# A change to a kernel

A Trainium2 kernel in Tile. Each change is traced through the code before it is run; then its result is given, and at the end why.

## The inputs

From the reference program:

~~~python
D_MODEL = 1024
BATCH = 1
SEQ = 256
DEPTH = 2
CHUNK = 64
Q_BLOCK = 128
MEM_LEN = 256
GMLP_BLOCK = 128
A_GROUPS = 4
A_CH = 128
A_WIDTH = A_GROUPS * A_CH
B_HEADS = 4
B_HEAD_DIM = 128
B_WIDTH = B_HEADS * B_HEAD_DIM
C_HEADS = 4
C_QK_DIM = 64
C_V_DIM = 2 * C_QK_DIM
C_WIDTH = C_HEADS * C_V_DIM
D_GROUPS = 8
D_WIDTH = 512
CONV_W = 3
EVEN_IN = 2 * A_WIDTH + 3 * B_WIDTH + B_HEADS
ODD_IN = 2 * (2 * C_HEADS * C_QK_DIM) + C_WIDTH + 3 * D_WIDTH
EVEN_MIX = A_WIDTH + B_WIDTH
ODD_MIX = C_WIDTH + D_WIDTH
M_HEADS = 4
M_HEAD_DIM = D_MODEL // M_HEADS
D_FF = 2816
N_EXPERTS = 8
TOP_K = 2
D_FF_EXPERT = 3584
REL_BUCKETS = 32
REL_MAX_DIST = 128
EPS = 1e-6
N_EVEN = (DEPTH + 1) // 2
N_ODD = DEPTH // 2
kernel_name = 'hybrid_streaming_encoder_gmlp_fox_diffattn_shortconv_moe'
~~~

The reference program's inputs, by name, type and shape:

~~~text
x: float32 [1, 256, 1024]
mem: float32 [1, 256, 1024]
norm_mix: float32 [2, 1024]
norm_mem_q: float32 [2, 1024]
norm_mem_kv: float32 [2, 1024]
norm_ffn: float32 [2, 1024]
norm_final: float32 [1024]
even_w_in: float32 [1, 1024, 2564]
fox_b_f: float32 [1, 4]
gmlp_v_gain: float32 [1, 512]
gmlp_w_s: float32 [1, 4, 128, 128]
gmlp_b_s: float32 [1, 4, 128]
even_w_out: float32 [1, 1024, 1024]
odd_w_in: float32 [1, 1024, 3072]
diff_lambda_q1: float32 [1, 64]
diff_lambda_k1: float32 [1, 64]
diff_lambda_q2: float32 [1, 64]
diff_lambda_k2: float32 [1, 64]
diff_subln_gain: float32 [1, 512]
conv_w: float32 [1, 3, 512]
odd_w_out: float32 [1, 1024, 1024]
rel_bias: float32 [32, 4]
mem_w_q: float32 [2, 1024, 1024]
mem_w_kv: float32 [2, 1024, 2048]
mem_w_o: float32 [2, 1024, 1024]
ffn_w_gate: float32 [1, 1024, 2816]
ffn_w_up: float32 [1, 1024, 2816]
ffn_w_down: float32 [1, 2816, 1024]
router_w: float32 [1, 1024, 8]
moe_w_gate: float32 [1, 8, 1024, 3584]
moe_w_up: float32 [1, 8, 1024, 3584]
moe_w_down: float32 [1, 8, 3584, 1024]
~~~

## The kernel

This version passes the check below. Parts that the changes do not touch are left out, as marked.

~~~python
import math
from contextlib import ExitStack
import numpy as np
import concourse.bass as bass
import concourse.tile as tile
from concourse import mybir
from concourse.masks import make_identity
from concourse._compat import with_exitstack
F32 = mybir.dt.float32
F32R = mybir.dt.float32r
I32 = mybir.dt.int32
AF = mybir.ActivationFunctionType
OP = mybir.AluOpType
AX = mybir.AxisListType
PSUM = bass.MemoryType.PSUM
DRAM = bass.MemoryType.DRAM
P = 128
D = 1024
KT = D // P
S = 256
EPS = 1e-6
NEG = -1.0e30
H = 4
# ... lines 24 to 32 stand in the diff
LAM_INIT = 0.8 - 0.6 * math.exp(-0.3)
GELU_C = 2.0 * math.sqrt(2.0 / math.pi)
def rel_onehot():
    m = np.zeros((32, 512), np.float32)
    for i in range(512):
        rel = i - 255
        n = abs(rel)
        if n < 8:
            b = n
        else:
            b = 7 + sum(n >= t for t in (8, 12, 16, 23, 32, 46, 64, 91))
# ... lines 44 to 46 left out
def trunk_kernel(ctx: ExitStack, tc: tile.TileContext, io, out, stop=None):
    nc = tc.nc
    cp = ctx.enter_context(tc.tile_pool(name="const", bufs=1))
    xp = ctx.enter_context(tc.tile_pool(name="resid", bufs=1))
    rawp = ctx.enter_context(tc.tile_pool(name="raw", bufs=2))
    wp = ctx.enter_context(tc.tile_pool(name="wsplit", bufs=3))
    catp = ctx.enter_context(tc.tile_pool(name="cat", bufs=1))
    dp = ctx.enter_context(tc.tile_pool(name="dram", bufs=1, space=DRAM))
    psum = ctx.enter_context(ExitStack())
    mmp = psum.enter_context(tc.tile_pool(name="mm", bufs=2, space=PSUM))
    trp = psum.enter_context(tc.tile_pool(name="tr", bufs=2, space=PSUM))
    accp = psum.enter_context(tc.tile_pool(name="acc", bufs=4, space=PSUM))
    x = [xp.tile([P, D], F32, tag=f"x{t}", name=f"x{t}") for t in range(2)]
    ident = cp.tile([P, P], F32, tag="ident", name="ident")
    make_identity(nc, ident)
# ... lines 62 to 65 left out
    pools = {"raw": [(rawp, "raw")], "w": [wp], "split": WSPLIT}
    cnt = {"raw": 0, "w": 0}
    gate = []
    chain = {}
    def behind(*names):
        st = ExitStack()
        for nm in names:
            st.enter_context(tc.issue_after(chain[nm].ins))
        return st
    def pick(kind):
        lst = pools[kind]
        p = lst[cnt[kind] % len(lst)]
        cnt[kind] += 1
        return p
    def load_raw(src, a, b, parts=1):
        p, tag = pick("raw")
        r = p.tile([P, a, b], F32, tag=tag, name="raw")
        m = a // parts
        for i in range(parts):
            with behind(*gate):
                chain["dma"] = nc.sync.dma_start(r[:, i * m:(i + 1) * m, :], src[:, i * m:(i + 1) * m, :])
            gate.clear()
        return r
    def load_w(src, a, b, parts=1):
        r = load_raw(src, a, b, parts)
        p = pick("w")
        wh = p.tile([P, a, b], F32R, tag="wh", name="wh")
        wl = p.tile([P, a, b], F32R, tag="wl", name="wl")
        rf, hf, lf = (v.rearrange("p a b -> p (a b)") for v in (r, wh, wl))
        n = a * b // parts
        for part in range(parts):
            for i, c0, c1 in pools["split"]:
                sl = slice(part * n + c0 * n // 8, part * n + c1 * n // 8)
                if i == 0:
                    chain["wh"] = nc.scalar.activation(hf[:, sl], rf[:, sl], AF.Copy)
                elif i == 1:
                    chain["wl"] = nc.vector.tensor_sub(lf[:, sl], rf[:, sl], hf[:, sl].bitcast(F32))
                else:
                    nc.gpsimd.tensor_sub(lf[:, sl], rf[:, sl], hf[:, sl].bitcast(F32))
        return wh, wl
    def split_to(hi, lo, src):
        return (nc.scalar.activation(hi, src, AF.Copy),
                nc.vector.tensor_sub(lo, src, hi.bitcast(F32)))
    def mm3(jobs, w_left, first, last, bank=False):
        with ExitStack() as st:
            for i, (ps, ah, al, bh, bl) in enumerate(jobs):
                f = first and (i == 0 if bank else all(j[0] is not ps for j in jobs[:i]))
                mm = nc.tensor.matmul(ps, ah, bh, start=f, stop=False, skip_group_check=bank)
                if bank and i == 0:
                    st.enter_context(tc.issue_after(mm.ins))
                nc.tensor.matmul(ps, *((ah, bl) if w_left else (al, bh)), start=False, stop=False, skip_group_check=bank)
            for i, (ps, ah, al, bh, bl) in enumerate(jobs):
                e = last and all(j[0] is not ps for j in jobs[i + 1:])
                mm = nc.tensor.matmul(ps, *((al, bh) if w_left else (ah, bl)), start=False, stop=e, skip_group_check=bank)
        return mm
    def rstd_of(ss, n, w=1, out=None, eps=EPS):
        ms = sm.tile([P, w], F32, tag="ms", name="ms")
        nc.vector.tensor_scalar(ms, ss, 1.0 / n, eps, op0=OP.mult, op1=OP.add)
        rs = sm.tile([P, w], F32, tag="rs", name="rs") if out is None else out
        chain["Pool"] = nc.gpsimd.tensor_tensor(rs, ms, mhalf[:, :w], op=OP.pow)
        return rs
    def norm_rows(xt, g, dst):
        ss = sm.tile([P, 2], F32, tag="ss", name="ss")
        lo, hi = slice(0, D // 2), slice(D // 2, D)
        nc.scalar.activation(dst[:, lo], xt[:, lo], AF.Square, accum_out=ss[:, 0:1])
        nc.vector.tensor_scalar(ss[:, 0:1], ss[:, 0:1], 1.0 / D, EPS, op0=OP.mult, op1=OP.add)
        nc.scalar.activation(dst[:, hi], xt[:, hi], AF.Square, accum_out=ss[:, 1:2])
        rs = rstd_of(ss[:, 1:2], D, eps=ss[:, 0:1])
        for i, sl in enumerate((lo, hi)):
            chain["norm"] = nc.vector.scalar_tensor_tensor(dst[:, sl], xt[:, sl], rs, g[i] if type(g) is list else g[:, sl], op0=OP.mult, op1=OP.mult)
        return ss
    def out_proj(cat, w, order, hook=None):
        ch, cl = cat
        acc = [[accp.tile([P, 512], F32, tag="acc", name="acc") for _ in range(2)] for _ in range(2)]
        def step(i, t, w2):
            wh, wl = w2
            for n in range(2):
                mm3([(acc[t][n], ch[:, order[i] * 2 + k, t * P:(t + 1) * P], cl[:, order[i] * 2 + k, t * P:(t + 1) * P],
                      wh[:, k, n * 512:(n + 1) * 512], wl[:, k, n * 512:(n + 1) * 512])
                     for k in range(2)], False, i == 0, i == 3)
        def piece(i):
            return load_w(w[order[i] * 256:(order[i] + 1) * 256, :].rearrange("(k p) n -> p k n", p=P), 2, D)
        for i in range(2):
            w2 = piece(i)
            for t in range(2):
                step(i, t, w2)
        last = [piece(2), piece(3)]
        for t in range(2):
            for i in range(2):
                step(2 + i, t, last[i])
            if hook is not None:
                hook(t, acc)
        return acc
    def add_resid(acc, tiles=(0, 1)):
        for t in tiles:
            for n in range(2):
                sl = x[t][:, n * 512:(n + 1) * 512]
                chain["resid"] = nc.vector.tensor_tensor(sl, sl, acc[t][n], op=OP.add)
# ... lines 164 to 172 left out
    def route_consts():
# ... lines 174 to 179 left out
        nc.tensor.transpose(gcp, gcr, ident[0:KT, 0:KT])
# ... lines 181 to 194 left out
        iota2 = cp.tile([P, 2, SCAP], F32, tag="iota2", name="iota2")
        nc.gpsimd.iota(iota2, pattern=[[0, 2], [1, SCAP]], base=0, channel_multiplier=0,
# ... lines 197 to 201 left out
    pA = ctx.enter_context(tc.tile_pool(name="acts", bufs=1))
    ps2 = ctx.enter_context(tc.tile_pool(name="xs", bufs=2))
    with ExitStack() as pre:
        sm = pre.enter_context(tc.tile_pool(name="small", bufs=4))
        ec = pre.enter_context(tc.tile_pool(name="preconst", bufs=1))
        s4 = pre.enter_context(tc.tile_pool(name="s4", bufs=6))
        s6 = pre.enter_context(tc.tile_pool(name="s6", bufs=3))
        def bank(shape, name="mm"):
            return trp.tile(shape, F32, tag="tr", name=name)
        def t4(shape, name, dt=F32):
            return s4.tile(shape, dt, tag="s4", name=name)
        def load_gain(vec):
            g = pA.tile([P, D], F32, tag="gain", name="gain")
            nc.sync.dma_start(g, bcast(vec, 0, [[1, D]]))
            return g
        def transpose_into(xs, t, dh, dl, wide=False):
            for gidx in range(2):
                if t and wide:
                    ps = accp.tile([P, 4, P], F32, tag="acc", name="tps")
                else:
                    ps = bank([P, 4, P], "tps")
                for k in range(4):
                    kk = gidx * 4 + k
                    nc.tensor.transpose(ps[:, k, :], xs[:, kk * P:(kk + 1) * P], ident)
                sl = (slice(None), slice(gidx * 4, gidx * 4 + 4), slice(t * P, (t + 1) * P))
                split_to(dh[sl], dl[sl], ps)
        def xnorm_T(vec, src, kind, g0=None, wide=False):
            g = load_gain(vec) if g0 is None else g0
            dh = pA.tile([P, KT, S], F32R, tag=kind + "h", name=kind + "h")
            dl = pA.tile([P, KT, S], F32R, tag=kind + "l", name=kind + "l")
            for t in range(2):
                xs = ps2.tile([P, D], F32, tag="xs", name="xs")
                if kind == "m":
                    nc.sync.dma_start(xs, src[0, t * P:(t + 1) * P, :])
                    xt = xs
                    junk = s4.tile([P, D], F32, tag="s4", name="junk")
                    ss = sm.tile([P, 1], F32, tag="ss", name="ss")
                    nc.scalar.activation(junk, xt, AF.Square, accum_out=ss)
                    rs = rstd_of(ss, D)
                    nc.vector.scalar_tensor_tensor(xs, xt, rs, g, op0=OP.mult, op1=OP.mult)
# ... lines 242 to 246 left out
        def proj_ws(act, w, ncols, c0, into=None):
            ah, al = act
            wh, wl = load_w(w[:, c0:c0 + 256].rearrange("(k p) n -> p k n", p=P), KT, 256)
            ps = mmp.tile([P, 2, S], F32, tag="mm", name="pws") if into is None else into
            for f in range(2):
                o = ps[:, f, :]
                mm3([(o, wh[:, k, f * P:(f + 1) * P], wl[:, k, f * P:(f + 1) * P], ah[:, k, :], al[:, k, :])
                     for k in range(KT)], True, True, True)
            return ps
        def proj_ts(act, w, c0):
            ah, al = act
            pss = [accp.tile([P, 512], F32, tag="acc", name="pts") for _ in range(2)]
            for half in range(2):
                wh, wl = load_w(w[half * 512:(half + 1) * 512, c0:c0 + 512].rearrange("(k p) n -> p k n", p=P), 4, 512)
                for t in range(2):
                    mm3([(pss[t], ah[:, half * 4 + k, t * P:(t + 1) * P], al[:, half * 4 + k, t * P:(t + 1) * P],
                          wh[:, k, :], wl[:, k, :]) for k in range(4)], False, half == 0, half == 1)
            return pss
        def gelu(dst, src):
            n = dst.shape[-1]
            z = t4([P, n], "gz")
            nc.scalar.activation(z, src, AF.Copy, scale=0.5)
# ... lines 269 to 275 left out
        def mem_norm(l):
            mem_kv["T"] = xnorm_T(io["norm_mem_kv"][l], io["mem"], "m", wide=l == 0)
            mem_kv["K"] = pA.tile([P, KT, S], F32, tag="K", name="K")
            mem_kv["V"] = []
        def mem_k_piece(l, i):
            ps = proj_ws(mem_kv["T"], io["mem_w_kv"][l], 256, i * 256)
            nc.scalar.activation(mem_kv["K"][:, 2 * i:2 * i + 2, :], ps, AF.Copy)
        def mem_v_half(l, i):
            pss = proj_ts(mem_kv["T"], io["mem_w_kv"][l], D + i * 512)
            if i == 0:
                v = pA.tile([P, 2, 2, 512], F32R, tag="V", name="V")
                v = [v[:, j, :, :] for j in range(2)]
            else:
                v = [s6.tile([P, 2, 512], F32R, tag="s6", name="V") for _ in range(2)]
            mem_kv["V"].append(v)
            for t in range(2):
                split_to(v[0][:, t, :], v[1][:, t, :], pss[t])
        def mem_attend(l, xT, filler):
            K, V = mem_kv["K"], mem_kv["V"]
            def query(h):
                ps = proj_ws(xT, io["mem_w_q"][l], 256, h * 256)
                q = t4([P, 2, 2, S], "mq", F32R)
                nc.scalar.activation(q[:, 0, :, :], ps, AF.Copy, scale=1.0 / 16.0)
# ... lines 299 to 301 left out
                split_to(k[:, 0, :, :], k[:, 1, :, :], K[:, 2 * h:2 * h + 2, :])
                return q, k
            def probs(h, q, k, pr):
                lg = bank([P, 2, S], "mlg")
                ts = [slice(t * P, (t + 1) * P) for t in range(2)]
                mm3([(lg[:, t, :], q[:, 0, c, ts[t]], q[:, 1, c, ts[t]], k[:, 0, c, :], k[:, 1, c, :])
# ... lines 308 to 317 left out
            pr2 = [t4([P, 2, 2, S], "mpr") for _ in range(2)]
# ... lines 319 to 324 left out
            def transposed(h):
                tp = bank([P, 2, S], "mtp")
                for kt in range(2):
                    for t in range(2):
                        nc.tensor.transpose(tp[:, kt, t * P:(t + 1) * P], prob[h][:, t, kt * P:(kt + 1) * P], ident)
# ... lines 330 to 339 left out
                o = mmp.tile([P, 2, S], F32, tag="mm", name="mo")
# ... lines 341 to 353 left out
        row = pA.tile([1, D], F32, tag="gain", name="row")
# ... lines 355 to 357 left out
        first = [accp.tile([P, 512], F32, tag="acc", name="gp") for _ in range(2)]
# ... lines 359 to 382 left out
        def probs_T(L, h, name):
            tp = bank([P, 3, P], name)
# ... lines 385 to 389 left out
        def even_mixer(xT):
# ... lines 391 to 416 left out
            cps = accp.tile([P, 2, 4], F32, tag="acc", name="cps")
# ... lines 418 to 451 left out
            for h in range(H):
# ... lines 453 to 455 left out
                o = mmp.tile([P, S], F32, tag="mm", name="eo")
                hs = slice(h * P, (h + 1) * P)
# ... lines 458 to 469 left out
            for t in range(2):
# ... lines 471 to 475 left out
                rs = rstd_of(ss, 128, H)
# ... lines 477 to 496 left out
        def ffn(xT):
            xh, xl = xT
            hh, hl = cat_tiles()
            acc = [[accp.tile([P, 512], F32, tag="acc", name="acc") for _ in range(2)] for _ in range(2)]
            nch = DFF // 256
            def gate_up(c):
                gp = proj_ws(xT, io["ffn_w_gate"][0], 256, c * 256)
                up = proj_ws(xT, io["ffn_w_up"][0], 256, c * 256, bank([P, 2, S], "pwu"))
                sg = t4([P, 2, S], "fsg")
# ... lines 506 to 509 left out
            def down(c):
                wh, wl = load_w(io["ffn_w_down"][0][c * 256:(c + 1) * 256, :].rearrange("(k p) n -> p k n", p=P), 2, D)
                j = (c % 4) * 2
                for t in range(2):
                    mm3([(acc[t][n], hh[:, j + k, t * P:(t + 1) * P], hl[:, j + k, t * P:(t + 1) * P],
                          wh[:, k, n * 512:(n + 1) * 512], wl[:, k, n * 512:(n + 1) * 512])
                         for n in range(2) for k in range(2)], False, c == 0, c == nch - 1)
# ... lines 517 to 565 left out
        def odd_mixer(xT, bias):
# ... lines 567 to 569 left out
            for i in range(2):
                ps = proj_ws(xT, w, 256, i * 256)
                nc.scalar.activation(qT[:, 2 * i:2 * i + 2, :], ps, AF.Copy, scale=0.125)
            for i in range(2):
                ps = proj_ws(xT, w, 256, 512 + i * 256)
                nc.scalar.activation(kT[:, 2 * i:2 * i + 2, :], ps, AF.Copy)
            L = [s6.tile([P, H, 384], F32, tag="s6", name=f"oL{s}") for s in range(2)]
            sums = [None, None]
            for s in range(2):
# ... lines 579 to 586 left out
                mx = sm.tile([P, H, 2], F32, tag="omx", name="omx", bufs=2)
                sums[s] = sm.tile([P, H, 2], F32, tag="osum", name="osum", bufs=2)
# ... lines 589 to 604 left out
            for t in range(2):
                nc.scalar.activation(v[:, t, :], pss[t], AF.Copy)
            cat = cat_tiles()
            ov = [accp.tile([P, H, P], F32, tag="acc", name="oo") for _ in range(2)]
            pts = [probs_T(L[0], 0, "opt")]
            for h in range(H):
                if h + 1 < H:
                    pts.append(probs_T(L[0], h + 1, "opt"))
                pt = pts[h]
                hs = slice(h * P, (h + 1) * P)
                nc.tensor.matmul(ov[0][:, h, :], pt[:, 0, :], v[:, 0, hs], start=True, stop=True)
                nc.tensor.matmul(ov[1][:, h, :], pt[:, 1, :], v[:, 0, hs], start=True, stop=False)
                nc.tensor.matmul(ov[1][:, h, :], pt[:, 2, :], v[:, 1, hs], start=False, stop=True)
            for t in range(2):
# ... lines 619 to 622 left out
                rs = rstd_of(ss, 128, H)
                nc.vector.tensor_scalar(rs, rs, 1.0 - LAM_INIT, None, op0=OP.mult)
                for h in range(H):
                    nc.vector.scalar_tensor_tensor(o[:, h, :], ov[t][:, h, :], rs[:, h:h + 1],
                                                   gSub[:, h * P:(h + 1) * P], op0=OP.mult, op1=OP.mult)
                tp = bank([P, H, P], "ont")
                for h in range(H):
                    nc.tensor.transpose(tp[:, h, :], o[:, h, :], ident)
                split_to(cat[0][:, 0:4, t * P:(t + 1) * P], cat[1][:, 0:4, t * P:(t + 1) * P], tp)
            for i in range(2):
                hT = t4([P, 2, S], "chT")
                ps = proj_ws(xT, w, 256, 1536 + i * 256)
                nc.scalar.activation(hT, ps, AF.Copy)
                ps = proj_ws(xT, w, 256, 2560 + i * 256)
                y = t4([P, 2, S], "cy")
                nc.vector.tensor_tensor(y, hT, ps, op=OP.mult)
                c = hT
# ... lines 640 to 648 left out
                split_to(cat[0][:, 4 + 2 * i:6 + 2 * i, :], cat[1][:, 4 + 2 * i:6 + 2 * i, :], c)
# ... lines 650 to 682 left out
    with ExitStack() as moe:
        mA = moe.enter_context(tc.tile_pool(name="macts", bufs=1))
        sm = moe.enter_context(tc.tile_pool(name="msmall", bufs=2))
        m2 = moe.enter_context(tc.tile_pool(name="macts2", bufs=2))
        raw2 = moe.enter_context(tc.tile_pool(name="raw2", bufs=RAW2))
        def mbank(shape, name="mm"):
            return trp.tile(shape, F32, tag="tr", name=name)
        xl = mA.tile([P, 2, D], F32R, tag="xl", name="xl")
        comb = mA.tile([P, 2, NE + 1], F32, tag="comb", name="comb")
        msk = mA.tile([P, 2, NE], F32, tag="msk", name="msk")
        pos = mA.tile([P, 2, NE], F32, tag="pos", name="pos")
        lgs = mA.tile([P, 2, NE], F32, tag="lgs", name="lgs")
        rank = mA.tile([P, 2, NE], F32, tag="rank", name="rank")
        byp = mA.tile([P, 4, NE], F32, tag="byp", name="byp")
        pm = mA.tile([P, NE, NE], F32, tag="pm", name="pm")
        cint = mA.tile([1, NE + 1], I32, tag="cint", name="cint")
        ids = [0] + [None] * (NE - 1)
        rht = pA.tile([P, 2, KT, P], F32, tag="V", name="rht")
        hN = [ps2.tile([P, D], F32, tag="xs", name=f"h{t}") for t in range(2)]
        g = pA.tile([P, D], F32, tag="gain", name="g")
        nc.gpsimd.dma_start(g, bcast(io["norm_ffn"][1], 0, [[1, D]]))
        se_first = m2.tile([P, 2, P], F32, tag="sg", name="se", bufs=1)
        first_gather = []
        def route(t, acc):
            add_resid(acc, (t,))
            ht = rht[:, t, :, :]
            for gidx in range(2):
                tp = mbank([P, 4, P], "rtp")
                for k in range(4):
                    kk = gidx * 4 + k
                    nc.tensor.transpose(tp[:, k, :], x[t][:, kk * P:(kk + 1) * P], ident)
                chain["ht"] = nc.scalar.activation(ht[:, gidx * 4:gidx * 4 + 4, :], tp, AF.Copy)
            lp = mmp.tile([P, NE], F32, tag="mm", name="rlp")
            for kk in range(KT):
                chain["lp"] = nc.tensor.matmul(lp, ht[:, kk, :], wr[:, kk, :], start=kk == 0, stop=kk == KT - 1)
# ... lines 718 to 721 left out
            junk = mA.tile([P, 512], F32, tag="y", name="junk")
            with behind("ht"):
                for n in range(2):
                    chain["ACT"] = nc.scalar.activation(junk, x[t][:, n * 512:(n + 1) * 512], AF.Square,
                                                        accum_out=ss[:, n:n + 1])
            nc.vector.tensor_tensor(ss[:, 0:1], ss[:, 0:1], ss[:, 1:2], op=OP.add)
            rstd_of(ss[:, 0:1], D, out=comb[:, t, NE:NE + 1])
            c1 = sm.tile([P, NE, NE], F32, tag="c1", name="c1", bufs=1)
            c2 = sm.tile([P, NE, NE], F32, tag="c2", name="c2", bufs=1)
# ... lines 731 to 740 left out
            def gather(t, i):
                for k in range(4):
                    kk = i * 4 + k
                    nc.tensor.matmul(first_gather[i][:, k, :], hN[t][:, kk * P:(kk + 1) * P], se_first[:, t, :],
                                     start=t == 0 and k == 0, stop=t == 1, skip_group_check=True)
            if t:
                first_gather.extend(accp.tile([P, 4, P], F32, tag="acc", name="xg") for _ in range(2))
                with behind("lp"):
                    gather(0, 0)
            pp = mmp.tile([P, NE], F32, tag="mm", name="pp")
            if t:
                nc.tensor.matmul(pp, ones, msk[:, 0, :], start=True, stop=False)
            chain["pp"] = nc.tensor.matmul(pp, ustr, msk[:, t, :], start=t == 0, stop=True)
# ... lines 754 to 762 left out
        def places():
            cc = mbank([P, NE], "cc")
# ... lines 765 to 769 left out
            c1 = sm.tile([P, NE, NE], F32, tag="c1", name="c1", bufs=1)
# ... lines 771 to 776 left out
            for i, src in enumerate((pos[:, 0, :], pos[:, 1, :], iota[:, 0:NE], cc)):
                c2 = sm.tile([P, NE, NE], F32, tag="c2", name="c2", bufs=1)
# ... lines 779 to 782 left out
            nc.vector.tensor_scalar(over[:, 1:2], byp[:, 3, SMALL[-1]:SMALL[-1] + 1], float(CAP - SCAP), None, op0=OP.add)
# ... lines 784 to 786 left out
            for p in range(1, NE):
                ids[p] = nc.values_load(cint[0:1, p:p + 1], engines=[mybir.EngineType.SP], min_val=0, max_val=NE - 1,
                                        skip_runtime_bounds_check_because="an expert's number lies in 0..7")
        def gates():
            for t in range(2):
# ... lines 792 to 803 left out
                nc.scalar.activation(ge[:, 1:2], ge[:, 0:1], AF.Exp, scale=comb[:, t, NE:NE + 1])
# ... lines 805 to 809 left out
                c2 = sm.tile([P, NE, NE], F32, tag="c2", name="c2", bufs=1)
                nc.vector.tensor_tensor(c2, pm, s0[:, None, :].to_broadcast([P, NE, NE]), op=OP.mult)
                nc.vector.tensor_reduce(comb[:, t, 0:NE], c2, axis=AX.X, op=OP.add)
        def slots(dst, t, e):
            at = byp[:, t, e:e + 1] if ids[1] is not None else pos[:, t, e:e + 1]
            chain["DVE"] = nc.vector.tensor_scalar(dst, iota2 if e in SMALL else iota, at, None, op0=OP.is_equal)
        def gained(kk, e, n, src):
            dh, dl = (xg_all[i][:, 0:n, kk, :] for i in range(2))
            g1 = gc[:, kk:kk + 1]
            chain["ACT"] = nc.scalar.activation(dh, src, AF.Copy, scale=g1)
            for i in range(n):
                if e + i in SMALL:
                    dst = hi = dh[:, i, SCAP:P]
                    rows = src[:, i, SCAP:P]
                else:
                    dst, hi, rows = dl[:, i, :], dh[:, i, :], src[:, i, :]
                chain["DVE"] = nc.vector.scalar_tensor_tensor(dst, rows, g1, hi.bitcast(F32), op0=OP.mult, op1=OP.subtract)
        def xg_of(i):
            return [a[:, i, :, :] for a in xg_all]
        def gather_pair(e):
            n = min(2, NE - e)
            se = m2.tile([P, 2, 2, P], F32R, tag="sg", name="sp", bufs=1)
# ... lines 832 to 834 left out
            for q in range(4):
                if q < 2:
                    ps = mbank([P, 2, 2, P], "xg")
                else:
                    ps = accp.tile([P, 2, 2, P], F32, tag="acc", name="xg")
                for k in range(2):
                    kk = 2 * q + k
                    sl = slice(kk * P, (kk + 1) * P)
                    for t in range(2):
                        nc.tensor.matmul(ps[:, k, :, :], xh[t][:, sl], se[:, t, :, :], start=t == 0, stop=False)
# ... lines 845 to 851 stand in the diff
                slots(se[:, t, :], t, e)
            return se
        def slot_rstd(e):
            se = one_hot(e)
            tp = mbank([P, 1], "rsp")
            for t in range(2):
                nc.tensor.matmul(tp, se[:, t, :], comb[:, t, NE:NE + 1], start=t == 0, stop=t == 1)
            rs = m2.tile([P, 1], F32, tag="rs", name="rs")
            nc.vector.tensor_copy(rs, tp)
            return rs
        def slots_T(e):
            se = one_hot(e)
            tp = mbank([P, 2, P], "setp")
            for t in range(2):
                nc.tensor.transpose(tp[:, t, :], se[:, t, :], ident)
# ... lines 867 to 875 stand in the diff
                    f = first and which == 0 and all(j[0] is not ps for j in jobs[:i])
                    e = last and which == 1 and all(j[0] is not ps for j in jobs[i + 1:])
                    mm = nc.tensor.matmul(ps, a, b[which], start=f, stop=e)
            return mm
        def gate_up(e, c, xg, ready=(), between=None):
            xgh, xgl = xg
            res = []
            ready = list(ready)
            for w in (wg, wu):
# ... lines 885 to 943 stand in the diff
            return y
        def scatter(e, st, y, n):
            sl = slice(n * 512, (n + 1) * 512)
            for t in range(2):
                ps = mbank([P, 512], "sc")
                for i in range(2):
                    nc.tensor.matmul(ps, st[:, t, :], y[:, i, :], start=i == 0, stop=i == 1)
                nc.vector.scalar_tensor_tensor(x[t][:, sl], ps, comb[:, t, e:e + 1], x[t][:, sl],
                                               op0=OP.mult, op1=OP.add)
        acc = out_proj(cat, io["mem_w_o"][1], (0, 1, 2, 3), hook=route if stop is None else None)
        if stop is not None:
            add_resid(acc)
        if done(4):
            return
        pools["raw"] = ([(rawp, "raw")] + [(pA, tag) for tag in ("mh", "ml", "nh", "nl", "K")]
                        + [(raw2, "raw")] * RAW2 + [(pA, "V"), (rawp, "raw")])
        cnt["raw"] = cnt["w"] = 0
        pools["split"] = WSPLIT_MOE
        xg_all = [catp.tile([P, 2, KT, P], F32R, tag=tg, name=tg) for tg in ("ch", "cl")]
        xg = xg_of(1)
        w_first = [gate_piece(wg, 0, 0, 0)]
        with behind("ACT", "DVE", "Pool"):
# ... lines 966 to 972 stand in the diff
                hi, lo = (a[:, 1, i * 4:i * 4 + 4, :] for a in xg_all)
                chain["ACT"] = nc.scalar.activation(hi, first_gather[i], AF.Copy)
                chain["DVE"] = nc.vector.tensor_sub(lo, first_gather[i], hi.bitcast(F32))
        xh = [ps2.tile([P, D], F32R, tag="xs", name=f"xh{t}") for t in range(2)]
        def final_gain():
            p, tag = pick("raw")
            row = p.tile([1, D], F32, tag=tag, name="gfrow")
            nc.sync.dma_start(row, io["norm_final"].rearrange("(a n) -> a n", a=1))
            p, tag = pick("raw")
            gf = p.tile([P, D], F32, tag=tag, name="gf")
            for n in range(2):
                ps = accp.tile([P, 512], F32, tag="acc", name="gfp")
                nc.tensor.matmul(ps, ones[0:1, :], row[:, n * 512:(n + 1) * 512], start=True, stop=True)
                nc.scalar.activation(gf[:, n * 512:(n + 1) * 512], ps, AF.Copy)
            return gf
        twice = mA.tile([P, SCAP], F32, tag="twice", name="twice")
        for i in range(2):
            nc.gpsimd.tensor_copy(twice[i * SCAP:(i + 1) * SCAP, :], ident[i * SCAP:(i + 1) * SCAP, i * SCAP:(i + 1) * SCAP])
        prev = y = st = nrs = pyacc = gf = None
        for e in range(NE):
            for c in range(nch):
                if e == NE - 1 and c == nch - 1:
                    gf = final_gain()
                def between():
                    nonlocal y, st, nrs
# ... lines 998 to 1004 stand in the diff
                if e == 0 and c == 0:
                    with behind("ACT", "DVE"):
                        gu = gate_up(e, c, xg, w_first)
                        rs = slot_rstd(0)
                else:
                    gu = gate_up(e, c, xg, between=between)
                if e == 0 and c in (1, 2):
                    with behind("wh", "wl"):
                        if c == 1:
                            places()
                            gates()
                        else:
                            for t in range(2):
                                split_to(xh[t], xl[:, t, :], x[t])
# ... lines 1019 to 1029 stand in the diff
                        pyacc = nacc
# ... lines 1031 to 1037 stand in the diff
            yo = [pA.tile([P, 2, D], F32, tag=("ml", "V")[t], name="yo") for t in range(2)]
            ss = [sm.tile([P, 2], F32, tag="ss", name="ss") for _ in range(2)]
            lo, hi = slice(0, 512), slice(512, D)
            before(0)
            for t in range(2):
                nc.scalar.activation(yo[t][:, 1, lo], x[t][:, lo], AF.Square, accum_out=ss[t][:, 0:1])
                nc.gpsimd.tensor_tensor(yo[t][:, 0, lo], x[t][:, lo], gf[:, lo], op=OP.mult)
                nc.vector.tensor_scalar(ss[t][:, 0:1], ss[t][:, 0:1], 1.0 / D, EPS, op0=OP.mult, op1=OP.add)
            before(1)
            rs = []
            for t in range(2):
                nc.scalar.activation(yo[t][:, 1, hi], x[t][:, hi], AF.Square, accum_out=ss[t][:, 1:2])
                rs.append(rstd_of(ss[t][:, 1:2], D, eps=ss[t][:, 0:1]))
            for t in range(2):
# ... lines 1052 to 1061 stand in the diff
        cv = nc.values_load(cint[0:1, NE:NE + 1], min_val=0, max_val=S + CAP - SCAP,
                            skip_runtime_bounds_check_because="a count of 256 tokens lies in 0..256")
        with tc.If(cv > CAP):
            for e in range(NE):
                for r0 in range(SCAP if e in SMALL else CAP, S, P):
                    se = mA.tile([P, 2, P], F32, tag="y", name="se_o")
                    ws = min(P, S - r0)
                    if ws < P:
                        nc.vector.memset(se, 0.0)
                    po = sm.tile([P, 2], F32, tag="po", name="po")
                    nc.vector.tensor_scalar(po, byp[:, 0:2, e], float(-r0), None, op0=OP.add)
                    for t in range(2):
                        nc.vector.tensor_scalar(se[:, t, 0:ws], iota[:, 0:ws], po[:, t:t + 1], None, op0=OP.is_equal)
                    sr = m2.tile([P, 2, P], F32, tag="sg", name="sr_o", bufs=1)
# ... lines 1076 to 1078 left out
                    for gidx in range(2):
                        ps = mbank([P, 4, P], "xg_ps")
                        for k in range(4):
                            kk = gidx * 4 + k
                            for t in range(2):
                                for i, xx in enumerate((xh[t], xl[:, t, :])):
                                    nc.tensor.matmul(ps[:, k, :], xx[:, kk * P:(kk + 1) * P].bitcast(F32), sr[:, t, :],
                                                     start=t == i == 0, stop=t == i == 1)
                            nc.vector.tensor_scalar(xgo[:, kk, :], ps[:, k, :], gc[:, kk:kk + 1], None, op0=OP.mult)
                    tp = mbank([P, 3, P], "st_ps")
                    for t in range(2):
                        nc.tensor.transpose(tp[:, t, :], se[:, t, :], ident)
                    for t in range(2):
                        nc.tensor.matmul(tp[:, 2, 0:1], se[:, t, :], comb[:, t, e:e + 1], start=t == 0, stop=t == 1)
                    st = m2.tile([P, 2, P], F32, tag="st", name="st_o", bufs=1)
                    nc.vector.tensor_copy(st, tp[:, 0:2, :])
# ... lines 1095 to 1101 stand in the diff
                            raws = [load_raw(w[ids[e], half * 512:(half + 1) * 512, c * 512:(c + 1) * 512]
                                             .rearrange("(k p) n -> p k n", p=P), 4, 512) for half in range(2)]
                            for f in range(4):
                                for kk in range(KT):
                                    nc.tensor.matmul(ps[:, f, :], raws[kk // 4][:, kk % 4, f * P:(f + 1) * P],
                                                     xgo[:, kk, :], start=kk == 0, stop=kk == KT - 1)
                            sgs.append(ps)
                        ho = m2.tile([P, 4, P], F32, tag="sg", name="ho", bufs=1)
                        nc.scalar.activation(ho, sgs[0], AF.Silu)
                        nc.vector.tensor_tensor(ho, ho, sgs[1], op=OP.mult)
                        for half in range(2):
                            rr = c * 512 + half * 256
                            rw = load_raw(wd[ids[e], rr:rr + 256, :].rearrange("(k p) n -> p k n", p=P), 2, D)
                            for k in range(2):
# ... lines 1116 to 1122 stand in the diff
                        nc.vector.tensor_scalar(y[:, sl], yo[n], gs, None, op0=OP.mult)
                    for t in range(2):
                        for n in range(2):
                            sl = slice(n * 512, (n + 1) * 512)
                            ps = mbank([P, 512], "sc_o")
                            nc.tensor.matmul(ps, st[:, t, :], y[:, sl], start=True, stop=True)
                            nc.vector.tensor_tensor(x[t][:, sl], x[t][:, sl], ps, op=OP.add)
            finish(final_gain(), lambda n: None)
_INS = ["x", "mem", "norm_mix", "norm_mem_q", "norm_mem_kv", "norm_ffn", "norm_final", "even_w_in", "fox_b_f",
        "gmlp_v_gain", "gmlp_w_s", "gmlp_b_s", "even_w_out", "odd_w_in", "diff_lambda_q1", "diff_lambda_k1",
        "diff_lambda_q2", "diff_lambda_k2", "diff_subln_gain", "conv_w", "odd_w_out", "rel_bias", "mem_w_q",
        "mem_w_kv", "mem_w_o", "ffn_w_gate", "ffn_w_up", "ffn_w_down", "router_w", "moe_w_gate", "moe_w_up",
        "moe_w_down"]
def kernel(**inputs):
    import concourse.bacc as _bacc
    from concourse.bass_utils import run_bass_kernel_spmd as _run
    nc = _bacc.Bacc("TRN2", target_bir_lowering=False, num_devices=1)
    arrays, io = {}, {}
    for name in _INS:
        a = np.ascontiguousarray(inputs[name])
        arrays[f"in_{name}_dram"] = a
        io[name] = nc.dram_tensor(f"in_{name}_dram", a.shape, mybir.dt.from_np(a.dtype), kind="ExternalInput").ap()
    oh = rel_onehot()
    arrays["in_onehot_dram"] = oh
    io["onehot"] = nc.dram_tensor("in_onehot_dram", oh.shape, F32, kind="ExternalInput").ap()
    out = nc.dram_tensor("out_0_dram", (1, S, D), F32, kind="ExternalOutput").ap()
# ... lines 1149 to 1152 left out
~~~

## The check

Each version is built for the chip and then run in the instruction-level simulator with its race detector on. The run must end, and the outputs must be finite and agree with the reference within bounds. A version can fail by a data race, a semaphore race, a deadlock, NaN or inf, wrong values, a read of memory that it has not written, or a refusal by the build. The simulator fills memory that was never written with NaN and refuses most reads of bytes that still belong to an earlier tile. Tile gives a tile its slot at its first write; tiles of one tag take their slots in the order in which the code first writes them, while other ready work may be reordered; a deadlock over slots is found when the kernel is built.

## Change 1, to the kernel above

~~~diff
--- before.py
+++ after.py
@@ -24,9 +24,10 @@
 DFF = 2816
 DFFE = 3584
 NE = 8
-RAW2 = 4
+RAW2 = 3
 WSPLIT = ((0, 0, 4), (1, 0, 4), (0, 4, 8), (1, 4, 8))
 WSPLIT_MOE = ((0, 0, 4), (0, 4, 8), (1, 0, 8))
+CHUNKS = ((0, 1024), (1024, 1024), (2048, 1024), (3072, 512))
 CAP = 128
 SCAP = 64
 SMALL = (2, 4, 7)
@@ -845,7 +846,7 @@
                         nc.tensor.matmul(ps[:, k, :, :], xl[:, t, sl], se[:, t, :, :], start=False, stop=t == 1)
                     gained(kk, e, n, ps[:, k, 0:n, :])
         wg, wu, wd = io["moe_w_gate"][0], io["moe_w_up"][0], io["moe_w_down"][0]
-        nch = DFFE // 512
+        nch = len(CHUNKS)
         def one_hot(e):
             se = m2.tile([P, 2, P], F32, tag="sg", name="so", bufs=1)
             for t in range(2):
@@ -867,9 +868,10 @@
             st = m2.tile([P, 2, P], F32R, tag="st", name="st", bufs=1)
             nc.scalar.activation(st, tp, AF.Copy)
             return st
-        def gate_piece(w, e, c, half):
-            return load_w(w[ids[e], half * 512:(half + 1) * 512, c * 512:(c + 1) * 512]
-                          .rearrange("(k p) n -> p k n", p=P), 4, 512)
+        def gate_piece(w, e, c, i):
+            c0, n = CHUNKS[c]
+            k = 2048 // n
+            return load_w(w[ids[e], i * k * P:(i + 1) * k * P, c0:c0 + n].rearrange("(k p) n -> p k n", p=P), k, n)
         def mm2(jobs, first, last):
             for which in range(2):
                 for i, (ps, a, *b) in enumerate(jobs):
@@ -885,59 +887,69 @@
                 if res and between is not None:
                     with behind("PE"):
                         between()
-                ps = accp.tile([P, 512], F32, tag="acc", name="gu")
-                for half in range(2):
-                    wh, wl = ready.pop(0) if ready else gate_piece(w, e, c, half)
+                n = CHUNKS[c][1]
+                k, last = 2048 // n, n // 256 - 1
+                ps = [accp.tile([P, 512], F32, tag="acc", name="gu") for _ in range(n // 512)]
+                for i in range(last + 1):
+                    wh, wl = ready.pop(0) if ready else gate_piece(w, e, c, i)
+                    jobs = [(ps[m], xgh[:, i * k + j, :], xgl[:, i * k + j, :], wh[:, j, m * 512:(m + 1) * 512],
+                             wl[:, j, m * 512:(m + 1) * 512]) for m in range(len(ps)) for j in range(k)]
                     if e in SMALL:
-                        mm = mm2([(ps, xgh[:, half * 4 + k, :], wh[:, k, :], wl[:, k, :]) for k in range(4)],
-                                 half == 0, half == 1)
+                        mm = mm2([(p, a, u, v) for p, a, _, u, v in jobs], i == 0, i == last)
                     else:
-                        mm = mm3([(ps, xgh[:, half * 4 + k, :], xgl[:, half * 4 + k, :], wh[:, k, :], wl[:, k, :])
-                                  for k in range(4)], False, half == 0, half == 1)
+                        mm = mm3(jobs, False, i == 0, i == last)
                 res.append(ps)
                 chain["PE"] = mm
             return res
         def gated(e, res, rs):
+            m = len(res[0])
             if e in SMALL:
-                sg = m2.tile([P, 2, 512], F32, tag="sgs", name="sgs", bufs=1)
-                for i in range(2):
-                    nc.scalar.activation(sg[:, i, :], res[i], AF.Copy, scale=rs)
+                sg = m2.tile([P, 2, m, 512], F32, tag="sg", name="sgs", bufs=1)
+                for j in range(m):
+                    for i in range(2):
+                        nc.scalar.activation(sg[:, i, j, :], res[i][j], AF.Copy, scale=rs)
                 return sg
-            sg = m2.tile([P, 512], F32, tag="sg", name="sg", bufs=1)
-            nc.scalar.activation(sg, res[0], AF.Silu, scale=rs)
-            nc.vector.scalar_tensor_tensor(sg, res[1], rs, sg, op0=OP.mult, op1=OP.mult)
+            sg = m2.tile([P, m, 512], F32, tag="sg", name="sg", bufs=1)
+            for j in range(m):
+                nc.scalar.activation(sg[:, j, :], res[0][j], AF.Silu, scale=rs)
+                nc.vector.scalar_tensor_tensor(sg[:, j, :], res[1][j], rs, sg[:, j, :], op0=OP.mult, op1=OP.mult)
             return sg
-        def down_w(e, c, parts=1):
-            return [load_w(wd[ids[e], c * 512 + half * 256:c * 512 + half * 256 + 256, :]
-                           .rearrange("(k p) n -> p k n", p=P), 2, D, parts) for half in range(2)]
-        def to_hT(e, sg, pool=pA, tag="gain"):
-            if e in SMALL:
-                tp = mbank([P, 2, 4, SCAP], "htp")
-                for i in range(2):
-                    for k in range(4):
-                        nc.tensor.matmul(tp[:, i, k, :], sg[:, i, k * P:(k + 1) * P], twice, start=True, stop=True)
-                h = m2.tile([P, 4, SCAP], F32, tag="hsm", name="hsm", bufs=1)
-                nc.scalar.activation(h, tp[:, 0, :, :], AF.Silu)
-                nc.vector.tensor_tensor(h, h, tp[:, 1, :, :], op=OP.mult)
-                hs = pool.tile([P, 4, P], F32R, tag=tag, name="hs")
-                chain["hh"], chain["hl"] = split_to(hs[:, :, 0:SCAP], hs[:, :, SCAP:P], h)
-                return hs, None
-            tp = mbank([P, 4, P], "htp")
-            for k in range(4):
-                nc.tensor.transpose(tp[:, k, :], sg[:, k * P:(k + 1) * P], ident)
-            hs = pool.tile([P, 2, 4, P], F32R, tag=tag, name="hs")
-            hh, hl = hs[:, 0, :, :], hs[:, 1, :, :]
-            chain["hh"], chain["hl"] = split_to(hh, hl, tp)
-            return hh, hl
-        def down(c, hT, yacc, w2, ns=(0, 1)):
-            hh, hl = hT
+        def down_piece(e, c, i, parts=1):
+            f0 = CHUNKS[c][0] + i * 256
+            return load_w(wd[ids[e], f0:f0 + 256, :].rearrange("(k p) n -> p k n", p=P), 2, D, parts)
+        def to_hT(e, sg, homes):
+            hT = []
+            for j, (pool, tag) in zip(range(sg.shape[-2]), homes):
+                hs = pool.tile([P, 2, 4, P], F32R, tag=tag, name="hs")
+                if e in SMALL:
+                    tp = mbank([P, 2, 4, SCAP], "htp")
+                    for i in range(2):
+                        for k in range(4):
+                            nc.tensor.matmul(tp[:, i, k, :], sg[:, i, j, k * P:(k + 1) * P], twice, start=True, stop=True)
+                    h = m2.tile([P, 4, SCAP], F32, tag="hsm", name="hsm", bufs=1)
+                    nc.scalar.activation(h, tp[:, 0, :, :], AF.Silu)
+                    nc.vector.tensor_tensor(h, h, tp[:, 1, :, :], op=OP.mult)
+                    hh = hs[:, 0, :, :]
+                    chain["hh"], chain["hl"] = split_to(hh[:, :, 0:SCAP], hh[:, :, SCAP:P], h)
+                    hT.append((hh, None))
+                    continue
+                tp = mbank([P, 4, P], "htp")
+                for k in range(4):
+                    nc.tensor.transpose(tp[:, k, :], sg[:, j, k * P:(k + 1) * P], ident)
+                hh, hl = hs[:, 0, :, :], hs[:, 1, :, :]
+                chain["hh"], chain["hl"] = split_to(hh, hl, tp)
+                hT.append((hh, hl))
+            return hT
+        def down(c, hT, yacc, i, w2):
+            hh, hl = hT[i // 2]
+            wh, wl = w2
+            first, last = c == i == 0, c == nch - 1 and i == CHUNKS[c][1] // 256 - 1
+            kn = [(i % 2 * 2 + k, k, n) for n in range(2) for k in range(2)]
             if hl is None:
-                return mm2([(yacc[n], hh[:, half * 2 + k, :], w2[half][0][:, k, n * 512:(n + 1) * 512],
-                             w2[half][1][:, k, n * 512:(n + 1) * 512])
-                            for half in range(2) for n in ns for k in range(2)], c == 0, c == nch - 1)
-            return mm3([(yacc[n], hh[:, half * 2 + k, :], hl[:, half * 2 + k, :],
-                  w2[half][0][:, k, n * 512:(n + 1) * 512], w2[half][1][:, k, n * 512:(n + 1) * 512])
-                 for half in range(2) for n in ns for k in range(2)], False, c == 0, c == nch - 1)
+                return mm2([(yacc[n], hh[:, kk, :], wh[:, k, n * 512:(n + 1) * 512], wl[:, k, n * 512:(n + 1) * 512])
+                            for kk, k, n in kn], first, last)
+            return mm3([(yacc[n], hh[:, kk, :], hl[:, kk, :], wh[:, k, n * 512:(n + 1) * 512],
+                         wl[:, k, n * 512:(n + 1) * 512]) for kk, k, n in kn], False, first, last)
         def split_y(yacc, n, pool=mA, tag="y"):
             y = pool.tile([P, 2, 512], F32R, tag=tag, name="y")
             split_to(y[:, 0, :], y[:, 1, :], yacc[n])
@@ -966,7 +978,7 @@
             w_first.append(gate_piece(wg, 0, 0, 1))
         pools["split"] = ((0, 0, 4), (0, 4, 8), (2, 0, 2), (2, 2, 4), (2, 4, 6), (2, 6, 8))
         with behind("wh"):
-            w_first.append(gate_piece(wu, 0, 0, 0))
+            w_first.append(gate_piece(wg, 0, 0, 2))
         pools["split"] = WSPLIT_MOE
         with behind("wh", "wl"):
             for i in range(2):
@@ -998,7 +1010,7 @@
                     if c == 1 and e:
                         scatter(e - 1, st, y, 0)
                         y = split_y(pyacc, 1)
-                    elif c == 4:
+                    elif c == 2:
                         st = slots_T(e)
                     elif c == nch - 1 and e + 1 < NE:
                         nrs = slot_rstd(e + 1)
@@ -1019,11 +1031,12 @@
                 if c == nch - 1 and e % 2 == 0 and e + 1 < NE:
                     gather_pair(e + 1)
                 if prev is not None:
-                    w2 = down_w(*prev[:2])
+                    w2 = [down_piece(*prev[:2], i) for i in range(2)]
                 sg = gated(e, gu, rs)
                 if prev is not None:
                     pe, pc, phT, nacc = prev
-                    down(pc, phT, nacc, w2)
+                    for i in range(CHUNKS[pc][1] // 256):
+                        down(pc, phT, nacc, i, w2[i] if i < 2 else down_piece(pe, pc, i))
                     if c == 1 and e:
                         scatter(e - 1, st, y, 1)
                     if pc == nch - 1:
@@ -1031,7 +1044,7 @@
                         y = split_y(pyacc, 0)
                 if c == 0:
                     yacc = [mmp.tile([P, 512], F32, tag="mm", name=f"y{n}") for n in range(2)]
-                hT = to_hT(e, sg) if e + 1 < NE or c + 1 < nch else to_hT(e, sg, mA, "y")
+                hT = to_hT(e, sg, ((mA, "hs"), (pA, "gain")))
                 prev = (e, c, hT, yacc)
             xg, rs = xg_of(e % 2), nrs
         def finish(gf, before):
@@ -1052,10 +1065,11 @@
                 nc.scalar.activation(yo[t][:, 0, lo], yo[t][:, 0, lo], AF.Copy, scale=rs[t])
                 nc.vector.scalar_tensor_tensor(yo[t][:, 0, hi], x[t][:, hi], rs[t], gf[:, hi], op0=OP.mult, op1=OP.mult)
                 nc.sync.dma_start(out[0, t * P:(t + 1) * P, :], yo[t][:, 0, :])
-        pe, pc, (hh, hl), yacc = prev
+        pe, pc, hT, yacc = prev
         with behind("hh", "hl"):
-            w2 = down_w(pe, pc, 2)
-        down(pc, (hh, hl), yacc, w2)
+            w2 = [down_piece(pe, pc, i, 2) for i in range(2)]
+        for i in range(2):
+            down(pc, hT, yacc, i, w2[i])
         def last_scatter(n):
             scatter(pe, st, split_y(yacc, n, pA, ("gain", "nh")[n]), n)
         finish(gf, last_scatter)
@@ -1095,7 +1109,7 @@
                     gs = m2.tile([P, 1], F32, tag="rs", name="gs_o")
                     nc.vector.tensor_copy(gs, tp[:, 2, 0:1])
                     yo = [mmp.tile([P, 512], F32, tag="mm", name=f"yo{n}") for n in range(2)]
-                    for c in range(nch):
+                    for c in range(DFFE // 512):
                         sgs = []
                         for w in (wg, wu):
                             ps = accp.tile([P, 4, P], F32, tag="acc", name="gu_o")
@@ -1116,7 +1130,7 @@
                                 kk = half * 2 + k
                                 for n in range(2):
                                     nc.tensor.matmul(yo[n], ho[:, kk, :], rw[:, k, n * 512:(n + 1) * 512],
-                                                     start=c == 0 and kk == 0, stop=c == nch - 1 and kk == 3)
+                                                     start=c == 0 and kk == 0, stop=c == DFFE // 512 - 1 and kk == 3)
                     y = catp.tile([P, D], F32, tag="cl", name="y_o")
                     for n in range(2):
                         sl = slice(n * 512, (n + 1) * 512)
~~~

### Trace

**Step 1. The hunks in order.**
- RAW2 goes from 4 to 3. CHUNKS is new: widths 1024, 1024, 1024, 512.
- `nch` goes from 7 to 4.
- `gate_piece` takes a piece index. Pieces are [P, 2, 1024] or [P, 4, 512], both 8 KiB.
- `gate_up` holds one or two `acc` banks per weight.
- `gated` puts the small experts' tile into tag "sg" ([P,2,m,512]) and drops "sgs".
- `down_w` becomes `down_piece`. `to_hT` uses homes (mA,"hs") and (pA,"gain"). `down` works per piece.
- `w_first` holds gate pieces 0, 1, 2.
- `slots_T` moves to c == 2.
- The main loop loads two down pieces early and the rest inside the loop.
- The tail takes two down pieces from `prev`.
- The overflow branch uses `DFFE // 512` explicitly.

**Step 2. Weight indices.** For n = 1024, k = 2 and last = 3. Rows are i*256 to i*256+256, columns c0 to c0+1024. Stationary `xgh[:, i*2+j, :]` matches row block i*2+j. For n = 512, k = 4 and last = 1, covering rows 0..511 and 512..1023 with columns 3072..3583. The widths sum to 3584. Both shapes hold 2048 elements, so the split in eighths still covers everything.

**Step 3. `w_first`.** At e = 0, c = 0 the pops come in the order wg 0, 1, 2, then `gate_piece(w, e, c, 3)` follows, and then four wu pieces. The three prepared tiles fill the three `wsplit` slots. The fourth first write waits for piece 0's matmuls, which precede it and do not depend on it. No cycle there.

**Step 4. Accumulation flags.** In `mm3`, start is true only for the first job on each `ps` object at i == 0, so banks m = 0 and m = 1 each get one start. Jobs run m outer, j inner. Stop falls on the last job per bank at i == last. `mm2` behaves alike. For `down`, first is `c == i == 0` and last is c = 3, i = 1. Each `yacc[n]` is its own bank, so each group opens and closes once. `hT[i // 2]` with `i % 2 * 2 + k` gives blocks 0..3 of each 512 half, matching `f0 = c0 + i*256`.

**Step 5. PSUM slots.** `acc` has four. Chunks 0 to 2 use two for gate and two for up, all read by `gated` before the next `gate_up`. `gather_pair` takes two `acc` tiles while `gu` is unread, but only at c = 3, where `gu` holds two: 2 + 2 = 4. At e = 7, c = 3 `final_gain` runs after chunk 2's `gated`. At the start `first_gather`'s two are read before `gate_up` in code order.

**Step 6. SBUF tags.** "sg" grows from 2 KiB to 8 KiB, "sgs" loses 4, "hs" adds 4, and one raw2 slot removes 8. The net is -2 KiB, so space is not at risk. On "sg" with one slot, `one_hot` in `between` of chunk c writes after `to_hT` of c-1 read the previous tile. `gather_pair`'s tile is consumed before `gated`. "hs" and "gain" are rewritten only after `down` of the previous chunk. All of these orders close.

**Step 7. Which slot does `gf` get in the main path?** `gf` comes from `pick("raw")` and lives until `finish`, so the rotation position matters, and RAW2 alters it. The list now has 1 + 5 + 3 + 2 = 11 entries: 0 rawp, 1 mh, 2 ml, 3 nh, 4 nl, 5 K, 6 to 8 raw2, 9 V, 10 rawp.
Per expert there are 8+8+8+4 = 28 gate/up pieces and 4+4+4+2 = 14 down pieces, 42 in all. Before `final_gain` at e = 7, c = 3: 7*42 = 294, plus 24 gate/up, plus 8 down (chunks 0 and 1) = 326. The row gets 326 mod 11 = 7 and `gf` gets 8, both raw2.
The ten later picks 328..337 take entries 9, 10, 0, 1, 2, 3, 4, 5, 6, 7. The two on raw2 (336, 337) can use the slots of pick 325 and of the row, so `gf`'s slot is not demanded. `yo` then uses ml and V, and `split_y` uses gain and nh, none of them holding `gf`. This path completes.

**Step 8. The same question for the overflow branch.** It ends in `finish(final_gain(), lambda n: None)`, traced at build whatever `cv` is. The printed lines reset the counter nowhere in between, so it starts at 326 + 2 + 10 = 338.
The loop `range(SCAP if e in SMALL else CAP, S, P)` gives r0 = 64, 192 for experts 2, 4, 7 and only 128 for the other five: 6 + 5 = 11 passes. Each pass runs `range(DFFE // 512)` = 7 chunks, with two `load_raw` for each of wg and wu and two for wd: 6 per chunk, 42 per pass. That is 462 picks, and 462 mod 11 = 0.
The counter stands at 800. The row takes 800 mod 11 = 8 (raw2), and `gf` takes 801 mod 11 = 9, which is `(pA, "V")`.

**Step 9. What `finish` does with V.** `yo = [pA.tile([P, 2, D], F32, tag=("ml", "V")[t], ...)]`, and pA has `bufs=1`. The first write of `yo[1]` is `nc.scalar.activation(yo[t][:, 1, lo], x[t][:, lo], AF.Square, ...)` at t = 1. It needs V's only slot, which `gf` holds.
`gf` is released after all its readers. Among these is `nc.gpsimd.tensor_tensor(yo[t][:, 0, lo], x[t][:, lo], gf[:, lo], ...)` at t = 1, as well as the hi half's `scalar_tensor_tensor(... gf[:, hi] ...)`. Those readers write `yo[1]` itself, so they need the slot they would have to free. No reordering breaks the cycle.

**Step 10. Does the passing version escape by count?** There the list had 12 entries with raw2 at 6 to 9. The total is also 800 before the branch's `final_gain`: row 800 mod 12 = 8, `gf` 801 mod 12 = 9, raw2. No conflict, so the count agrees with that version passing. Lines 1076 to 1078 are left out; an extra pick there would shift the count, but none is shown.

**Step 11. Weighing.** Indices, flags, PSUM banks and the main path's slots hold. The fault is `gf` sharing the single slot of tag "V" with `yo[1]` in the overflow branch's `finish`. It is certain on every schedule and is met when slots are assigned during the build, before any instruction runs. The forecast is a slot deadlock found at build time.

Verdict before the run: it deadlocks (chance of passing: 6 in 100).

### Result

The version deadlocked.

~~~text
DeadlockException: Deadlock detected!
Tile yo_21276 (needed by I-21283, InstTensorTensor from kernel.py::1057) is waiting for a slot of tag 'V' of pool 'acts' (bufs=1); all of that tag's slots are held by gf_21268.
If the tiles on a line above must be live at the same time, raise bufs= for their tag or give some of them another tag.
  line 1163, in kernel: with tile.TileContext(nc) as tc:
~~~

## Trying a fix

Step 9 found this fault: gf_21268 holds tag 'V' of pool 'acts' (bufs=1), and I-21283 is the Pool product that reads `gf` while writing yo_21276. The branch's `final_gain` must draw outside 'ml' and 'V'; pinning it to `raw2` keeps RAW2 at 3.

~~~diff
--- before.py
+++ after.py
@@ -1142,4 +1142,5 @@
                             nc.tensor.matmul(ps, st[:, t, :], y[:, sl], start=True, stop=True)
                             nc.vector.tensor_tensor(x[t][:, sl], x[t][:, sl], ps, op=OP.add)
+            pools["raw"] = [(raw2, "raw")]
             finish(final_gain(), lambda n: None)
 _INS = ["x", "mem", "norm_mix", "norm_mem_q", "norm_mem_kv", "norm_ffn", "norm_final", "even_w_in", "fox_b_f",
~~~

The branch's row and `gf` now take two of the three `raw2` slots, whose earlier holders are released by matmuls that precede them. `yo` then finds `ml` and `V` free of `gf`, whatever the pick count. No later pick sees the shortened list, and no space is added. The main path's `gf` already sits in `raw2`. The remaining risk is a race or wrong value that the build failure hid. Chance of passing: 86 in 100.

The patched version passed the check.

The run confirms that moving this branch's row and `gf` to `raw2` ends the deadlock, and the check found no race or wrong value behind it. The printed text does not show whether the check's inputs make `cv > CAP`; if they do not, the run shows for this branch only that it builds. The patched version was not run on a chip. Of the two tiles only `gf` had to stay out of 'ml' and 'V': the row is read only by matmuls that do not need `yo`. The patch cures the fault for the check, keeps every part of the change, and gives up only the other raw homes for those two tiles. The main path's `final_gain()` still depends on its pick count, which this patch leaves as it is.

## Why change 1 failed

Two tiles that are live together cannot share a tag with one slot: a write of `yo[1]` that reads `gf` cannot wait for `gf` to be released. The rule comes from the message and the pool's `bufs=1`. Before the change the same pick 801, as counted from the printed lines, fell on a raw2 slot of the 12-entry list, and only that arithmetic protected these lines. Drawing from `raw2` alone removes the dependence on the count.

On a chip. The build stops while the instructions are being ordered, so no program exists and nothing reaches a chip.

The trace in hindsight. Steps 8 and 9 decided it and hold: the 800 earlier picks, `gf` at entry 9, and `yo[1]` needing the same slot of "V". Step 9 names the Square activation as the first write of `yo[1]`, which is so in code order; the message names the Pool multiply, which that step also cites as a reader of `gf`. Step 10 left open a possible extra pick in left-out lines. The message shows `gf` in "V", as counted; it does not rule out one more pick in each pass, since 11 passes would add 11 picks and leave the entry mod 11 as it was. Steps 2 to 7 found nothing, and the patched version leaves those parts as they are and passed the check.

To carry over. When a change alters the length of a rotating list of tile homes, or the number of picks made from it, recount the rotation up to every long-lived tile drawn from it, in conditional branches too, and compare its pool and tag with the tiles allocated while it is live.
